# Compressed-branch key/value projections moved to split-precision matmuls, with the depthwise-convolution taps redistributed between engines

A Trainium2 kernel in Tile, reviewed for correctness before it was run.

## The reference

~~~python
import math
import jax, jax.numpy as jnp
from jax import lax
import numpy as np
D_MODEL = 1024
BATCH = 1
SEQ = 256
DEPTH = 1
MEM_LEN = 256
HEAD_DIM = 64
N_HEADS = D_MODEL // HEAD_DIM
N_KV_GROUPS = 4
HEADS_PER_GROUP = N_HEADS // N_KV_GROUPS
CMP_BLOCK = 32
CMP_STRIDE = 16
SEL_BLOCK = 64
SEL_TOP_N = 16
WINDOW = 512
Q_BLOCK = 128
SEL_Q_CHUNK = 16
CONV_CH = D_MODEL
CONV_WIDTH = 31
X_HEADS = 4
X_HEAD_DIM = D_MODEL // X_HEADS
D_FF = int(math.ceil(8 * D_MODEL / 3 / 256)) * 256
REL_BUCKETS = 32
REL_MAX_DIST = 128
EPS = 1e-6
SPLIT_SIZES = (
    2 * CONV_CH,
    N_HEADS * HEAD_DIM,
    N_KV_GROUPS * HEAD_DIM,
    N_KV_GROUPS * HEAD_DIM,
    N_KV_GROUPS * HEAD_DIM,
    N_KV_GROUPS * HEAD_DIM,
    N_KV_GROUPS * HEAD_DIM,
    N_KV_GROUPS * HEAD_DIM,
    3 * N_HEADS,
    D_MODEL,
    D_MODEL,
)
N_IN = sum(SPLIT_SIZES)
SPLIT_POINTS = tuple(int(v) for v in np.cumsum(SPLIT_SIZES)[:-1])
kernel_name = "hybrid_conformer_nsa_block"
def rms_norm(x, g):
    xf = x.astype(jnp.float32)
    y = xf * lax.rsqrt(jnp.mean(xf * xf, axis=-1, keepdims=True) + EPS)
    return (y * g.astype(jnp.float32)).astype(x.dtype)
def layer_norm(x, g, b):
    xf = x.astype(jnp.float32)
    mu = jnp.mean(xf, axis=-1, keepdims=True)
    xc = xf - mu
    y = xc * lax.rsqrt(jnp.mean(xc * xc, axis=-1, keepdims=True) + EPS)
    return (y * g.astype(jnp.float32) + b.astype(jnp.float32)).astype(x.dtype)
def t5_bucket(dist):
    n = jnp.maximum(dist, 0)
    max_exact = REL_BUCKETS // 2
    nf = jnp.maximum(n, 1).astype(jnp.float32)
    large = max_exact + (jnp.log(nf / max_exact) / math.log(REL_MAX_DIST / max_exact)
                         * (REL_BUCKETS - max_exact)).astype(jnp.int32)
    large = jnp.minimum(large, REL_BUCKETS - 1)
    return jnp.where(n < max_exact, n, large)
def masked_softmax(s, mask):
    s = jnp.where(mask, s, -1e30)
    m = jnp.max(s, axis=-1, keepdims=True)
    p = jnp.where(mask, jnp.exp(s - m), 0.0)
    return p / jnp.maximum(jnp.sum(p, axis=-1, keepdims=True), 1e-30)
def conv_module(u, dw_w, dw_b, ln_g, ln_b, pw_w):
    a, gt = jnp.split(u, 2, axis=-1)
    v = a * jax.nn.sigmoid(gt)
    v = lax.conv_general_dilated(
        v, dw_w[:, None, :], window_strides=(1,),
        padding=((CONV_WIDTH - 1, 0),),
        dimension_numbers=("NWC", "WIO", "NWC"),
        feature_group_count=CONV_CH) + dw_b
    v = jax.nn.silu(layer_norm(v, ln_g, ln_b))
    return v @ pw_w
def compress_blocks(blocks, pos, w1, w2):
    z = blocks + pos[None, None, :, None, :]
    z = jnp.einsum("bnlgd,lde->bnge", z, w1)
    return jax.nn.silu(z) @ w2
def nsa_attention(q, kc, vc, ks, vs, kw, vw, gate_logits, cmp_pos, cmp_w1, cmp_w2, rel_bias):
    B, S = q.shape[0], q.shape[1]
    G, R, Dh = N_KV_GROUPS, HEADS_PER_GROUP, HEAD_DIM
    scale = 1.0 / math.sqrt(Dh)
    qg = q.reshape(B, S, G, R, Dh)
    t = jnp.arange(S)
    n_cmp = (S - CMP_BLOCK) // CMP_STRIDE + 1
    cidx = np.arange(n_cmp)[:, None] * CMP_STRIDE + np.arange(CMP_BLOCK)[None, :]
    k_cmp = compress_blocks(kc[:, cidx], cmp_pos[0], cmp_w1[0], cmp_w2[0])
    v_cmp = compress_blocks(vc[:, cidx], cmp_pos[1], cmp_w1[1], cmp_w2[1])
    c_end = jnp.arange(n_cmp) * CMP_STRIDE + CMP_BLOCK - 1
    dist_c = t[:, None] - c_end[None, :]
    bias_c = rel_bias[t5_bucket(dist_c)].reshape(S, n_cmp, G, R).transpose(2, 3, 0, 1)
    s_c = jnp.einsum("bsgrd,bngd->bgrsn", qg, k_cmp).astype(jnp.float32) * scale + bias_c
    p_cmp = masked_softmax(s_c, dist_c >= 0)
    o_cmp = jnp.einsum("bgrsn,bngd->bsgrd", p_cmp.astype(v_cmp.dtype), v_cmp)
    n_sel = S // SEL_BLOCK
    top_n = min(SEL_TOP_N, n_sel)
    jj = np.arange(n_cmp)[:, None] * CMP_STRIDE
    mm0 = np.arange(n_sel)[None, :] * SEL_BLOCK
    overlap = ((jj < mm0 + SEL_BLOCK) & (jj + CMP_BLOCK > mm0)).astype(np.float32)
    imp = jnp.einsum("bgrsn,nm->bsgm", p_cmp, jnp.asarray(overlap))
    blk_t = (t // SEL_BLOCK)[:, None]
    mm = jnp.arange(n_sel)[None, :]
    forced = (mm == 0) | (mm == blk_t) | (mm == blk_t - 1)
    valid = mm <= blk_t
    score = jnp.where(forced[None, :, None, :], jnp.inf,
                      jnp.where(valid[None, :, None, :], imp, -jnp.inf))
    _, sel_idx = lax.top_k(score, top_n)
    ksg = ks.reshape(B, n_sel, SEL_BLOCK, G, Dh).transpose(0, 3, 1, 2, 4)
    vsg = vs.reshape(B, n_sel, SEL_BLOCK, G, Dh).transpose(0, 3, 1, 2, 4)
    bias_g = rel_bias.reshape(REL_BUCKETS, G, R)
    nc = S // SEL_Q_CHUNK
    q_ch = qg.reshape(B, nc, SEL_Q_CHUNK, G, R, Dh).swapaxes(0, 1)
    i_ch = sel_idx.reshape(B, nc, SEL_Q_CHUNK, G, top_n).swapaxes(0, 1)
    starts = jnp.arange(nc) * SEL_Q_CHUNK
    b_ix = jnp.arange(B)[:, None, None, None]
    g_ix = jnp.arange(G)[None, None, :, None]
    n_keys = top_n * SEL_BLOCK
    def sel_chunk(args):
        qc, ic, st = args
        kg = ksg[b_ix, g_ix, ic].reshape(B, SEL_Q_CHUNK, G, n_keys, Dh)
        vg = vsg[b_ix, g_ix, ic].reshape(B, SEL_Q_CHUNK, G, n_keys, Dh)
        kpos = (ic[..., None] * SEL_BLOCK + jnp.arange(SEL_BLOCK)).reshape(B, SEL_Q_CHUNK, G, n_keys)
        tq = st + jnp.arange(SEL_Q_CHUNK)
        dist = tq[None, :, None, None] - kpos
        bias = bias_g[t5_bucket(dist), g_ix]
        s = jnp.einsum("bqgrd,bqgkd->bqgrk", qc, kg).astype(jnp.float32) * scale \
            + bias.swapaxes(-1, -2)
        p = masked_softmax(s, (dist >= 0)[:, :, :, None, :])
        return jnp.einsum("bqgrk,bqgkd->bqgrd", p.astype(vg.dtype), vg)
    o_slc = lax.map(sel_chunk, (q_ch, i_ch, starts)).swapaxes(0, 1).reshape(B, S, G, R, Dh)
    nq = S // Q_BLOCK
    kwp = jnp.pad(kw, ((0, 0), (WINDOW, 0), (0, 0), (0, 0)))
    vwp = jnp.pad(vw, ((0, 0), (WINDOW, 0), (0, 0), (0, 0)))
    q_bl = qg.reshape(B, nq, Q_BLOCK, G, R, Dh).swapaxes(0, 1)
    def win_block(args):
        qb, i = args
        start = i * Q_BLOCK
        kb = lax.dynamic_slice_in_dim(kwp, start, Q_BLOCK + WINDOW, axis=1)
        vb = lax.dynamic_slice_in_dim(vwp, start, Q_BLOCK + WINDOW, axis=1)
        tq = start + jnp.arange(Q_BLOCK)
        kpos = start - WINDOW + jnp.arange(Q_BLOCK + WINDOW)
        dist = tq[:, None] - kpos[None, :]
        mask = (dist >= 0) & (dist < WINDOW) & (kpos[None, :] >= 0)
        bias = rel_bias[t5_bucket(dist)].reshape(Q_BLOCK, Q_BLOCK + WINDOW, G, R).transpose(2, 3, 0, 1)
        s = jnp.einsum("bqgrd,bkgd->bgrqk", qb, kb).astype(jnp.float32) * scale + bias
        p = masked_softmax(s, mask)
        return jnp.einsum("bgrqk,bkgd->bqgrd", p.astype(vb.dtype), vb)
    o_win = lax.map(win_block, (q_bl, jnp.arange(nq))).swapaxes(0, 1).reshape(B, S, G, R, Dh)
    g = jax.nn.sigmoid(gate_logits).reshape(B, S, 3, G, R, 1)
    o = g[:, :, 0] * o_cmp + g[:, :, 1] * o_slc + g[:, :, 2] * o_win
    return o.reshape(B, S, N_HEADS * HEAD_DIM)
def hybrid_mixer(h, w_in, conv_dw_w, conv_dw_b, conv_ln_g, conv_ln_b, conv_pw_w,
                 cmp_pos, cmp_w1, cmp_w2, w_out, rel_bias):
    B, S = h.shape[0], h.shape[1]
    (u_conv, q, kc, vc, ks, vs, kw, vw, g_nsa_heads, g_conv, g_attn) = jnp.split(
        h @ w_in, SPLIT_POINTS, axis=-1)
    kv_shape = (B, S, N_KV_GROUPS, HEAD_DIM)
    conv_out = conv_module(u_conv, conv_dw_w, conv_dw_b, conv_ln_g, conv_ln_b, conv_pw_w)
    nsa_out = nsa_attention(
        q.reshape(B, S, N_HEADS, HEAD_DIM),
        kc.reshape(kv_shape), vc.reshape(kv_shape), ks.reshape(kv_shape),
        vs.reshape(kv_shape), kw.reshape(kv_shape), vw.reshape(kv_shape),
        g_nsa_heads.reshape(B, S, 3, N_HEADS), cmp_pos, cmp_w1, cmp_w2, rel_bias)
    y = jax.nn.sigmoid(g_conv) * conv_out + jax.nn.sigmoid(g_attn) * nsa_out
    return y @ w_out
def cross_attention(h, mem, wq, wkv, wo):
    B, S = h.shape[0], h.shape[1]
    M = mem.shape[1]
    q = (h @ wq).reshape(B, S, X_HEADS, X_HEAD_DIM)
    k, v = jnp.split(mem @ wkv, 2, axis=-1)
    k = k.reshape(B, M, X_HEADS, X_HEAD_DIM)
    v = v.reshape(B, M, X_HEADS, X_HEAD_DIM)
    s = jnp.einsum("bshd,bmhd->bhsm", q, k).astype(jnp.float32) / math.sqrt(X_HEAD_DIM)
    p = jax.nn.softmax(s, axis=-1).astype(v.dtype)
    o = jnp.einsum("bhsm,bmhd->bshd", p, v).reshape(B, S, X_HEADS * X_HEAD_DIM)
    return o @ wo
def swiglu(h, w_in, w_out):
    a, b = jnp.split(h @ w_in, 2, axis=-1)
    return (jax.nn.silu(a) * b) @ w_out
def setup_inputs(seed: int = 0) -> dict:
    key = jax.random.key(seed)
    ks = jax.random.split(key, 24)
    f32 = jnp.float32
    def nrm(k, shape, scale):
        return jax.random.normal(k, shape, f32) * scale
    def gain(k, shape):
        return 1.0 + 0.02 * jax.random.normal(k, shape, f32)
    return {
        "x": jax.random.normal(ks[0], (BATCH, SEQ, D_MODEL), f32),
        "mem": jax.random.normal(ks[1], (BATCH, MEM_LEN, D_MODEL), f32),
        "norm_mix_g": gain(ks[2], (DEPTH, D_MODEL)),
        "w_in": nrm(ks[3], (DEPTH, D_MODEL, N_IN), D_MODEL ** -0.5),
        "conv_dw_w": nrm(ks[4], (DEPTH, CONV_WIDTH, CONV_CH), CONV_WIDTH ** -0.5),
        "conv_dw_b": nrm(ks[5], (DEPTH, CONV_CH), 0.02),
        "conv_ln_g": gain(ks[6], (DEPTH, CONV_CH)),
        "conv_ln_b": nrm(ks[7], (DEPTH, CONV_CH), 0.02),
        "conv_pw_w": nrm(ks[8], (DEPTH, CONV_CH, D_MODEL), CONV_CH ** -0.5),
        "cmp_pos": nrm(ks[9], (DEPTH, 2, CMP_BLOCK, HEAD_DIM), 0.1),
        "cmp_w1": nrm(ks[10], (DEPTH, 2, CMP_BLOCK, HEAD_DIM, HEAD_DIM), (CMP_BLOCK * HEAD_DIM) ** -0.5),
        "cmp_w2": nrm(ks[11], (DEPTH, 2, HEAD_DIM, HEAD_DIM), HEAD_DIM ** -0.5),
        "w_out": nrm(ks[12], (DEPTH, D_MODEL, D_MODEL), D_MODEL ** -0.5),
        "norm_x_g": gain(ks[13], (DEPTH, D_MODEL)),
        "xq_w": nrm(ks[14], (DEPTH, D_MODEL, X_HEADS * X_HEAD_DIM), D_MODEL ** -0.5),
        "xkv_w": nrm(ks[15], (DEPTH, D_MODEL, 2 * X_HEADS * X_HEAD_DIM), D_MODEL ** -0.5),
        "xo_w": nrm(ks[16], (DEPTH, X_HEADS * X_HEAD_DIM, D_MODEL), (X_HEADS * X_HEAD_DIM) ** -0.5),
        "norm_ffn_g": gain(ks[17], (DEPTH, D_MODEL)),
        "ffn_in_w": nrm(ks[18], (DEPTH, D_MODEL, 2 * D_FF), D_MODEL ** -0.5),
        "ffn_out_w": nrm(ks[19], (DEPTH, D_FF, D_MODEL), D_FF ** -0.5),
        "rel_bias": nrm(ks[20], (REL_BUCKETS, N_HEADS), 0.5),
        "final_norm_g": gain(ks[21], (D_MODEL,)),
    }
def reference(x, mem, norm_mix_g, w_in, conv_dw_w, conv_dw_b, conv_ln_g, conv_ln_b,
              conv_pw_w, cmp_pos, cmp_w1, cmp_w2, w_out, norm_x_g, xq_w, xkv_w, xo_w,
              norm_ffn_g, ffn_in_w, ffn_out_w, rel_bias, final_norm_g):
    for l in range(DEPTH):
        h = rms_norm(x, norm_mix_g[l])
        x = x + hybrid_mixer(h, w_in[l], conv_dw_w[l], conv_dw_b[l], conv_ln_g[l], conv_ln_b[l],
                             conv_pw_w[l], cmp_pos[l], cmp_w1[l], cmp_w2[l], w_out[l], rel_bias)
        h = rms_norm(x, norm_x_g[l])
        x = x + cross_attention(h, mem, xq_w[l], xkv_w[l], xo_w[l])
        h = rms_norm(x, norm_ffn_g[l])
        x = x + swiglu(h, ffn_in_w[l], ffn_out_w[l])
    return rms_norm(x, final_norm_g)
_drawn_inputs = setup_inputs
def setup_inputs(seed=0):
    import zlib
    import numpy as np
    out = dict(_drawn_inputs(seed))
    spreads = {}
    factors = {'norm_mix_g': 6.244,
     'conv_dw_b': 11.177,
     'conv_ln_g': 20.724,
     'conv_ln_b': 21.775,
     'cmp_pos': 3.526,
     'norm_x_g': 142.515,
     'norm_ffn_g': 11.169,
     'final_norm_g': 20.835}
    for name, (base, spread) in spreads.items():
        noise = np.random.default_rng([zlib.crc32(name.encode()), seed]).standard_normal(out[name].shape)
        drawn = base * np.exp(spread * noise) if base else spread * noise
        out[name] = __import__('jax').numpy.asarray(drawn.astype(out[name].dtype))
    for name, factor in factors.items():
        out[name] = (out[name] * factor).astype(out[name].dtype)
    return out
~~~

## The kernel before

This version passed the check below.

Parts that the change does not touch are left out, as marked.

~~~python
import math
from contextlib import ExitStack
from itertools import chain
import concourse.bass as bass
import concourse.tile as tile
from concourse import mybir
from concourse._compat import with_exitstack
F32 = mybir.dt.float32
F32R = mybir.dt.float32r
AF = mybir.ActivationFunctionType
ALU = mybir.AluOpType
AX = mybir.AxisListType
P = 128
D = 1024
S = 256
NB = D // P
HEADS = 16
GROUPS = 4
HD = 64
TAPS = 31
PAD = TAPS - 1
D_FF = 2816
NF = D_FF // P
BUCKETS = 32
MAX_DIST = 128
EPS = 1e-6
BIG = 1e30
NCMP = 15
MIX = 6
FIRST_G, LAST_G = 21, 12
FIRST, PERIODS, AFTER, LEFT = 6, (6, 7, 5, 5, 6, 5, 4, 2), 2, 2
WARM = 10
FAST, STEPS = 7, (7, 0, 1, 2, 8, 3, 4, 5, 6)
CHUNKS = (
    [f"k{j}" for j in range(4)] + [f"u{j}" for j in range(8)]
    + ["kc", "vc"] + [f"q{j}" for j in range(4)] + ["ks", "kw", "vs", "vw"]
    + [f"ga{j}" for j in range(4)] + [f"gc{j}" for j in range(4)]
    + [f"pw{j}" for j in range(4)] + [f"wo{j}" for j in range(4)]
    + [f"xq{j}" for j in range(4)] + [f"v{j}" for j in range(4)]
    + [f"xo{j}" for j in range(4)] + [f"f{j}" for j in range(NF)]
)
CHUNK_AT = {n: i for i, n in enumerate(CHUNKS)}
PP_GMIX, PP_GX, PP_GF, PP_GO, PP_LG, PP_LB, PP_DB = (NB * i for i in range(7))
PP_DW = 7 * NB
PP_POS = PP_DW + NB * TAPS
PP_W2K = PP_POS + 32
PP_W2V = PP_W2K + P
PP_END = PP_W2V + HD
CP_ID, CP_CM, CP_HM = 0, P, P + 2
CP_GS = CP_HM + 8
CP_END = CP_GS + 3 * HEADS
def _buckets():
    half = BUCKETS // 2
    ratio = MAX_DIST // half
    res = []
    for n in range(S):
        if n < half:
            res.append(n)
            continue
        b = half
        while b < BUCKETS - 1 and n ** half >= half ** half * ratio ** (b + 1 - half):
            b += 1
        res.append(b)
    return res
def _groups():
    far = [S - 1 - (16 * n + 31) for n in range(16)]
    rows = [(_buckets()[d] + 1 if d >= 0 else 0) + 1 for d in far]
    groups, n = [], 0
    while n < 16:
        m = n
        while m < 16 and sum(rows[n:m + 1]) <= P:
            m += 1
        groups.append(list(range(n, m)))
        n = m
    return rows, groups
CROWS, CGROUPS = _groups()
RT_CB = 512
RT_END = RT_CB + 16 * HEADS
@with_exitstack
def tile_hybrid_block(
    ctx: ExitStack,
    tc: tile.TileContext,
    xt: bass.AP,
    memt: bass.AP,
    wst: bass.AP,
    wgn: bass.AP,
    wfo: bass.AP,
    gfo: bass.AP,
    w1: bass.AP,
    pp: bass.AP,
    cp: bass.AP,
    rel: bass.AP,
    cb: bass.AP,
    out: bass.AP,
):
    nc = tc.nc
    PSUM = bass.MemoryType.PSUM
    sb = ctx.enter_context(tc.tile_pool(name="sb", bufs=1))
    mmp = ctx.enter_context(tc.tile_pool(name="mmp", bufs=2, space=PSUM))
    axp = ctx.enter_context(tc.tile_pool(name="axp", bufs=1, space=PSUM))
    drp = ctx.enter_context(tc.tile_pool(name="drp", bufs=1, space=bass.MemoryType.DRAM))
    def long(name, slot, shape=(P, NB, S), dt=F32):
        return sb.tile(list(shape), dt, tag=f"L{slot}", name=name)
    def longs(names, slots, dt=F32R):
        return [long(n, i, dt=dt) for n, i in zip(names, slots)]
    def twin(name, dt=F32R, at=0):
        t = sb.tile([P, 2 * NB * S + 128], dt, tag="LL", name=name)[:, at:at + 2 * NB * S].rearrange("p (c k s) -> p c k s", c=2, k=NB)
        return t, t[:, 0], t[:, 1]
    def small(name, shape, dt=F32, tag=None, bufs=1):
        return sb.tile(shape, dt, tag=tag or name, name=name, bufs=bufs)
    def bank(name):
        four.append(0)
        if "s" in four[0] and len(four) % 2:
            return axp.tile([P, 2, S], F32, tag="s", name=name, bufs=2)
        return mmp.tile([P, 2, S], F32, tag="mm", name=name)
    four = ["s"]
    def aux(name, shape, tag, bufs):
        return axp.tile(shape, F32, tag=tag, name=name, bufs=bufs)
# ... lines 119 to 134 left out
    def split(w, shape, name):
# ... lines 136 to 143 left out
        n = 2 if name == "k1_0" else shape[1]
        with behind(*first.get(name, ())):
            copies = [nc.scalar.activation(hi[:, at:at + n], w[:, at:at + n], AF.Copy) for at in range(0, shape[1], n)]
            for at in range(0, shape[1], n):
                low = nc.vector.tensor_tensor(out=lo[:, at:at + n], in0=w[:, at:at + n], in1=f(hi[:, at:at + n]), op=ALU.subtract)
        splits[name] = copies[-1], low
        return hi, lo
    first, splits, apart = {}, {}, {}
    aparts = {}
    def set_apart(name, tag, low=None):
        pair = []
        def hi():
            pair.append(sb.tile([P, 1024 + 64 if low else 2 * 1024 + 112], F32R, tag=tag, name=f"{name}h"))
            return pair[0][:, 0:1024 + 64]
        def lo():
            if low:
                return sb.tile([P, 1024 + 112], F32R, tag=low, name=f"{name}l")[:, 112:]
            return pair[0][:, 1024 + 112:]
        apart[name], aparts[name] = hi, lo
    set_apart("k3_0", "L14", "L10")
    set_apart("xq1_0", "LL")
    set_apart("xq2_0", "LL")
    set_apart("xo0_1", "LL")
    set_apart("ks_0", "L11", "L13")
    set_apart("f2_0", "L9", "L0")
    def behind(*marks):
        stack = ExitStack()
        for m in marks:
            stack.enter_context(tc.issue_after(m.ins))
        return stack
    loads, held = {}, {}
    def ahead(name, slot, pieces=(4, 4)):
        w = held[name] = long(f"{name}w", slot, (P, NB, 256))
        at = 0
        for n in pieces:
            nc.sync.dma_start(w[:, at:at + n], wst[CHUNK_AT[name]][:, at:at + n])
            at += n
    def raw(name, i):
        if name in held:
            return held[name][:, 4 * i:4 * i + 4]
        w = small(f"{name}_{i}", [P, 4, 256], tag="w", bufs=4)
        loads[f"{name}_{i}"] = nc.sync.dma_start(w, wst[CHUNK_AT[name]][:, 4 * i:4 * i + 4])
        return w
    def halved(name, i):
        return split(raw(name, i), [P, 4, 256], f"{name}_{i}")
    def half(src, name):
        if name in held:
            w = held[name]
        else:
            w = small(name, list(src.shape), tag="w", bufs=4)
        nc.sync.dma_start(w, src)
        return split(w, list(src.shape), name)
    def product(o, wh, wl, xh, xl, start, stop):
        nc.tensor.matmul(o, lhsT=wh, rhs=xh, start=start, stop=False)
        nc.tensor.matmul(o, lhsT=wh, rhs=xl, start=False, stop=False)
        nc.tensor.matmul(o, lhsT=wl, rhs=xh, start=False, stop=stop)
    last = []
    def in_line():
        return behind(*last)
    def rows(ps, w, x, i, nat=False, line=True):
        for row, (wi, xi) in enumerate(((0, 0), (0, 1), (1, 0))):
            for b in range(2):
                cs = slice(b * P, b * P + P)
                for k in range(4):
                    kb = 4 * i + k
                    lhsT, rhs = (x[xi][:, kb, cs], w[wi][:, k]) if nat else (w[wi][:, k, cs], x[xi][:, kb])
                    with in_line() if line else ExitStack():
                        mm = nc.tensor.matmul(ps[:, b], lhsT=lhsT, rhs=rhs, start=row + b + kb == 0, stop=kb == NB - 1 and row == 2 and b == 1)
            if line:
                last[:] = [mm]
            yield
    def sweep(*args, **kw):
        for _ in rows(*args, **kw):
            pass
    in_order = CHUNKS[CHUNK_AT["ks"]:CHUNK_AT["pw0"]]
    def gemm(name, x, nat=False):
        ps = bank(f"ps_{name}")
        for i in range(2):
            sweep(ps, halved(name, i), x, i, nat, name in in_order)
        return ps
    def gemm_nat(name, x):
        return gemm(name, x, True)
    def whole(name, x):
        ps = bank(f"ps_{name}")
        for i in range(2):
            w = raw(name, i)
            for k in range(4):
                kb = 4 * i + k
                for b in range(2):
                    cs = slice(b * P, b * P + P)
                    mm = nc.tensor.matmul(ps[:, b], lhsT=w[:, k, cs], rhs=x[:, kb], start=kb + b == 0, stop=kb == NB - 1 and b == 1)
        last[:] = [mm]
        return ps
    def by_halves(names, x):
        pss = [mmp.tile([P, 2, S], F32, tag="mm", name=f"ps_{n}") if j < 2 else aux(f"ps_{n}", [P, 2, S], "s", 2)
               for j, n in enumerate(names)]
        for i in range(2):
            for n, ps in zip(names, pss):
                sweep(ps, halved(n, i), x, i, line=False)
                if i:
                    yield n, ps
    def part(hi, lo, src):
        copy = nc.scalar.activation(hi, src, AF.Copy)
        low = nc.vector.tensor_tensor(out=lo, in0=src, in1=f(hi), op=ALU.subtract)
        return copy, low
    def folded(a, eng):
        n = a.shape[1]
        while n > 1:
            n //= 2
            eng.tensor_tensor(out=a[:, 0:n], in0=a[:, 0:n], in1=a[:, n:2 * n], op=ALU.add)
        return a[:, 0]
    def newton(v, name):
        I32 = mybir.dt.int32
        g, t = (small(f"{c}_{name}", [P, 2]) for c in ("nr", "nt"))
        nc.vector.tensor_scalar(out=t.bitcast(I32), in0=v.bitcast(I32), scalar1=1, scalar2=None, op0=ALU.arith_shift_right)
        nc.vector.tensor_scalar(out=g.bitcast(I32), in0=t.bitcast(I32), scalar1=-1.0, scalar2=float(0x5F3759DF), op0=ALU.mult,
                                op1=ALU.add)
        for _ in range(4):
            nc.gpsimd.tensor_tensor(out=t, in0=g, in1=g, op=ALU.mult)
            nc.gpsimd.tensor_tensor(out=t, in0=t, in1=v, op=ALU.mult)
            nc.gpsimd.tensor_scalar(out=t, in0=t, scalar1=-0.5, scalar2=1.5, op0=ALU.mult, op1=ALU.add)
            nc.gpsimd.tensor_tensor(out=g, in0=g, in1=t, op=ALU.mult)
        return g
    def rnorm(sq, name, scale=1.0, tag="o"):
        ps = aux(f"rn_{name}", [P, 2, 2], tag, 1)
        sqs = sq if isinstance(sq, list) else [sq]
        for i, sq in enumerate(sqs):
            for tb in range(2):
                nc.tensor.matmul(ps[:, tb], lhsT=sq[:, tb * P:tb * P + P], rhs=ones[:, 0:2], start=i + tb == 0,
                                 stop=i == len(sqs) - 1 and tb == 1)
        r = small(f"r_{name}", [P, 2], tag="rnat", bufs=2)
        if name == "l":
            nc.vector.tensor_scalar(out=r, in0=ps[:, :, 0], scalar1=EPS, scalar2=None, op0=ALU.add)
            return newton(r, name)
        root = nc.scalar.activation(r, ps[:, :, 0], AF.Sqrt, scale=scale, bias=eps256 if scale != 1.0 else eps1)
        first[name] = root, nc.vector.reciprocal(r, r)
        return r
    def spread(r, name, tag="o"):
        ps = aux(f"sp_{name}", [P, S], tag, 1)
        for tb in range(2):
            nc.tensor.matmul(ps[:, tb * P:tb * P + P], lhsT=r[:, tb:tb + 1].to_broadcast([P, P]), rhs=ident,
                             start=True, stop=True)
        return ps
    warm = aux("warm", [P, P], "o", 1)
    for _ in range(WARM):
        nc.tensor.matmul(warm, lhsT=ones, rhs=ones, start=True, stop=True)
    memh, meml, hh, hl, kxh, kxl = longs(("memh", "meml", "hh", "hl", "kxh", "kxl"), range(6))
    mem, h = (memh, meml), (hh, hl)
    mem_t, hf = longs(("mem_t", "hf"), (6, 9), F32)
    _, xt_t, sq = twin("xtsq", F32)
    w = held["k0"] = long("k0w", 10, (P, NB, 256))
    for at in range(0, NB, 2):
        eng = nc.sync if at == 4 else nc.scalar
        eng.dma_start(mem_t[:, at:at + 2], memt[:, at:at + 2])
        nc.sync.dma_start(w[:, at:at + 2], wst[CHUNK_AT["k0"]][:, at:at + 2])
    ahead("k1", 14, (2, 2, 4))
    for i in range(2):
        nc.sync.dma_start(xt_t[:, 4 * i:4 * i + 4], xt[:, 4 * i:4 * i + 4])
    nc.sync.dma_start(cpt, cp)
    nc.sync.dma_start(ppt, pp)
    for name, slot in (("k2", 12), ("k3", 11), ("u0", 13)):
        ahead(name, slot)
    roots(0)
    small("gap", [P, 16])
    def kx(j):
        ps = gemm(f"k{j}", mem) if j else whole("k0", mem_t)
        with behind(*first["x3"] if j > 1 else ()):
            part(kxh[:, 2 * j:2 * j + 2], kxl[:, 2 * j:2 * j + 2], ps[:])
    kx(0)
    for i in range(2):
        hs = slice(4 * i, 4 * i + 4)
        part(memh[:, hs], meml[:, hs], mem_t[:, hs])
    kx(1)
    for i in range(2):
        hs = slice(4 * i, 4 * i + 4)
        nc.scalar.activation(sq[:, hs], xt_t[:, hs], AF.Square)
    for n in (4, 2):
        nc.vector.tensor_tensor(out=sq[:, 0:n], in0=sq[:, 0:n], in1=sq[:, n:2 * n], op=ALU.add)
    r1 = spread(rnorm([sq[:, 0], sq[:, 1]], "1"), "1")
    first["k2_1"] = first["1"]
    for i in range(4):
        hs = slice(2 * i, 2 * i + 2)
        for kb in (2 * i, 2 * i + 1):
            vec = nc.vector.scalar_tensor_tensor(out=hf[:, kb], in0=xt_t[:, kb], scalar=col(PP_GMIX, kb),
                                                 in1=r1, op0=ALU.mult, op1=ALU.mult)
        first[f"x{i}"] = part(hh[:, hs], hl[:, hs], hf[:, hs])
        if i == 2:
            first["k3_1"] = first["x0"][0], vec
    for name, i in (("u0_0", 2), ("u0_1", 3), ("u1_0", 3), ("u1_1", 3)):
        first[name] = first[f"x{i}"]
    for j in range(2, 4):
        kx(j)
    vp = [small(f"vt{j}", [P, 2, PAD + S], tag="vt", bufs=4) for j in range(NB // 2)]
    vt = [vp[j // 2][:, j % 2] for j in range(NB)]
    for j in range(NB // 2):
        nc.vector.memset(vp[j][:, :, :PAD], 0.0)
    yt = long("yt", 6)
    def taps_v(j, ts, out):
        acc = [aux(f"yp{j + i}", [P, S], "pt", 2) for i in range(2)]
        for t in ts:
            for i in range(2):
                k = j + i
                v, w = vt[k][:, t:t + S], col(PP_DW + TAPS * k, t)
                if t == ts[0]:
                    nc.vector.tensor_scalar(out=acc[i], in0=v, scalar1=w, scalar2=col(PP_DB, k) if t == 0 else 0.0,
                                            op0=ALU.mult, op1=ALU.add)
                else:
                    nc.vector.scalar_tensor_tensor(out=out[:, i] if t == ts[-1] else acc[i], in0=v, scalar=w,
                                                   in1=acc[i], op0=ALU.mult, op1=ALU.add)
                yield
    def taps_g(j, ts):
        y = yt[:, j:j + 2]
        for t in ts:
            pr = y if t == 0 else small(f"vw{j}_{t}", [P, 2, S], tag="vw", bufs=4)
            for i in range(2):
                v, w = vt[j + i][:, t:t + S], col(PP_DW + TAPS * (j + i), t)
                if t % MIX == MIX - 1:
                    nc.gpsimd.tensor_scalar(out=pr[:, i], in0=v, scalar1=w, scalar2=0.0, op0=ALU.mult, op1=ALU.add)
                else:
                    nc.scalar.activation(pr[:, i], v, AF.Identity, scale=w, bias=col(PP_DB, j + i) if t == 0 else 0.0)
            if t > 0:
                nc.gpsimd.tensor_tensor(out=y, in0=y, in1=pr, op=ALU.add)
            yield
    def joined(j, other):
        nc.gpsimd.tensor_tensor(out=yt[:, j:j + 2], in0=yt[:, j:j + 2], in1=other, op=ALU.add)
        yield
    part01, part67 = (small(n, [P, 2, S], tag="pr", bufs=4) for n in ("part01", "part67"))
    taps = range(TAPS)
    on_v = chain(taps_v(0, taps[FIRST_G:], part01), taps_v(2, taps, yt[:, 2:4]), taps_v(6, taps[LAST_G:], part67))
    on_g = chain(taps_g(0, taps[:FIRST_G]), joined(0, part01), taps_g(6, taps[:LAST_G]), taps_g(4, taps), joined(6, part67))
    def convolve(n_v, n_g, *marks):
        here = tc.cur_priority
        tc.cur_priority = here + 1500
        with behind(*marks):
            for _ in range(n_v):
                next(on_v, None)
            for _ in range(n_g):
                next(on_g, None)
        tc.cur_priority = here
    small("gap2", [P, 32])
    for j in range(NB):
        ps = gemm(f"u{j}", h)
        sg = small(f"sg{j}", [P, S], tag="sg", bufs=3)
        act = nc.scalar.activation(sg, ps[:, 1], AF.Sigmoid)
        vec = nc.vector.tensor_tensor(out=vt[j][:, PAD:], in0=ps[:, 0], in1=sg, op=ALU.mult)
        convolve((0, 4, 6, 6, 8, 8, 10, 12)[j], (0, 2, 3, 3, 4, 4, 4, 4)[j], act, vec)
    with behind(loads["u5_1"]):
        ahead("vc", 10)
    tables = long("tables", 12, (P, RT_END + len(CGROUPS) * S))
    relt, cbt = tables[:, 0:RT_END], tables[:, RT_END:].rearrange("p (i q) -> p i q", q=S)
    with behind(loads["u6_1"]):
        nc.sync.dma_start(relt, rel)
        nc.sync.dma_start(cbt, cb)
    rel_ps = aux("rel_ps", [P, 384], "s", 2)
    nc.tensor.matmul(rel_ps, lhsT=relt[:, 0:P], rhs=relt[:, P:512],
                     start=True, stop=True)
    nsc = small("nsc", [P, 2, HEADS, 16])
    cb_ps = aux("cb_ps", [P, 2, 16, HEADS], "s", 2)
    for qb in range(2):
        for i, ns in enumerate(CGROUPS):
            n0, n1 = ns[0], ns[-1] + 1
            nc.tensor.matmul(cb_ps[:, qb, n0:n1].rearrange("p n h -> p (n h)"), lhsT=cbt[:, i, qb * P:qb * P + P],
                             rhs=relt[:, RT_CB + 16 * n0:RT_CB + 16 * n1], start=True, stop=True)
    nc.scalar.activation(nsc, cb_ps.rearrange("p q n h -> p q h n"), AF.Copy)
    rel_sb = small("rel_sb", [HEADS, 384], tag="pr", bufs=4)
    nc.scalar.activation(rel_sb, rel_ps[:HEADS], AF.Copy)
    line = drp.tile([HEADS, 8, 384], F32, name="line")
    nc.sync.dma_start(line, rel_sb.unsqueeze(1).to_broadcast([HEADS, 8, 384]))
    row = line[:]
    def bias_of(hp):
        t = small(f"nb{hp}", [P, 2, S], tag="nb", bufs=2)
        for k in range(2):
            nc.sync.dma_start(t[:, k], bass.AP(tensor=row.tensor, offset=row.offset + 8 * 384 * (2 * hp + k) + P - 1,
                                               ap=[[384 - 16, 8], [-1, 16], [1, S]]))
        return t
    w1t = long("w1t", 14, (P, 2, 16, HD))
    with behind(loads["u7_1"]):
        nc.sync.dma_start(w1t, w1)
    zz = small("zz", [P, 2, 4 * 64], tag="pr", bufs=4)
    nc.vector.memset(zz, 0.0)
    kvt = long("kvt", 11, (P, 2, GROUPS, S))
    zins = long("zins", 13, (P, 2, 16, GROUPS, 16))
    for kv, name in enumerate(("kc", "vc")):
        ps = whole(name, hf)
        kc = kvt[:, kv]
        nc.scalar.activation(kc[0:64, 0::2, :], ps[0:64], AF.Copy)
        nc.scalar.activation(kc[64:128, 0::2, 0:S - 1], ps[0:64, :, 1:S], AF.Copy)
        nc.scalar.activation(kc[0:64, 1::2, :], ps[64:128], AF.Copy)
        act = nc.scalar.activation(kc[64:128, 1::2, 0:S - 1], ps[64:128, :, 1:S], AF.Copy)
        zin = zins[:, kv]
        nc.vector.memset(zin[:, :, :, NCMP:], 0.0)
        view = kc
        vec = nc.vector.tensor_tensor(
            out=zin[:, :, :, 0:NCMP],
            in0=bass.AP(tensor=view.tensor, offset=view.offset,
                        ap=[list(view.ap[0]), [2, 16], [S, GROUPS], [16, NCMP]]),
            in1=ppt[:, PP_POS + 16 * kv:PP_POS + 16 * kv + 16].unsqueeze(2).unsqueeze(3).to_broadcast(
                [P, 16, GROUPS, NCMP]), op=ALU.add)
        convolve(14 - 2 * kv, 5, act, vec)
    kcp = small("kcp", [P, GROUPS, 2, 16], F32R)
    vcs = small("vcs", [P, 2, HD], tag="sg", bufs=3)
    vals = long("vals", 12, (P, 2, HEADS * HD))
    vcm = vals[:, 0].rearrange("p (h d) -> p h d", h=HEADS)
    vst = vals[:, 1].rearrange("p (t b c) -> p t b c", t=2, b=2)
    def hidden():
        z_ps = aux("z_ps", [P, 64], "o", 1)
        for l in range(16):
            for kv in range(2):
                nc.tensor.matmul(z_ps[HD * kv:HD * kv + HD], lhsT=w1t[:, kv, l], rhs=zins[:, kv, l].rearrange("p g n -> p (g n)"),
                                 start=l == 0, stop=l == 15)
        zs = small("zs", [P, 64], tag="zs", bufs=2)
        nc.scalar.activation(zs, z_ps, AF.Sigmoid)
        nc.vector.tensor_tensor(out=zz[:HD, 0, :64], in0=z_ps[:HD], in1=zs[:HD], op=ALU.mult)
        nc.vector.tensor_tensor(out=zs[HD:], in0=z_ps[HD:], in1=zs[HD:], op=ALU.mult)
        nc.vector.tensor_copy(
            zz[HD:, 1].rearrange("p (g r n) -> p g r n", g=GROUPS, r=4),
            zs[HD:].rearrange("p (g n) -> p g n", g=GROUPS).unsqueeze(2).to_broadcast([HD, GROUPS, 4, 16]))
    def compressed():
        kc_ps = aux("kc_ps", [P, GROUPS, 16], "s0", 1)
        nc.tensor.matmul(kc_ps, lhsT=ppt[:, PP_W2K:PP_W2K + P], rhs=zz[:, 0, :64].rearrange("p (g n) -> p g n", g=GROUPS),
                         start=True, stop=True)
        part(kcp[:, :, 0], kcp[:, :, 1], kc_ps[:])
        vc_ps = aux("vc_ps", [P, 2, HD], "o", 1)
        for i in range(2):
            nc.tensor.matmul(vc_ps[:, i], lhsT=zz[:, 1, i * P:i * P + P], rhs=ppt[:, PP_W2V:PP_W2V + HD],
                             start=True, stop=True)
        nc.scalar.activation(vcs, vc_ps, AF.Copy)
    qt = twin("qt")[1:]
    for j in range(4):
        ps = whole(f"q{j}", hf)
        q0, q1 = ([qt[j // 2][:, 4 * (j % 2) + 2 * b + k] for b in range(2)] for k in range(2))
        for b in range(2):
            nc.scalar.activation(q0[b][0:64], ps[0:64, b], AF.Copy, scale=-0.125)
            act = nc.scalar.activation(q1[b][64:128], ps[64:128, b], AF.Copy, scale=-0.125)
        for b in range(2):
            nc.vector.scalar_tensor_tensor(out=q0[b][64:128], in0=ps[0:64, b], scalar=-0.125, in1=f(q0[b][0:64]),
                                           op0=ALU.mult, op1=ALU.subtract)
            vec = nc.vector.scalar_tensor_tensor(out=q1[b][0:64], in0=ps[64:128, b], scalar=-0.125, in1=f(q1[b][64:128]),
                                                 op0=ALU.mult, op1=ALU.subtract)
        convolve((12, 11, 8, 0)[j], 5, act, vec)
        with behind(*last):
            if j == 0:
                hidden()
            elif j == 2:
                compressed()
    kdh, kdl = (long(n, i, (P, GROUPS, 2, S), F32R) for n, i in (("kdh", 10), ("kdl", 14)))
    for br, name in enumerate(("ks", "kw")):
        ps = gemm(name, h)
        for lo, g in ((0, 0), (64, 1)):
            for to in (lo, 64 - lo):
                act = nc.scalar.activation(kdh[to:to + 64, g::2, br], ps[lo:lo + 64], AF.Copy)
        for lo, g in ((0, 0), (64, 1)):
            for to in (lo, 64 - lo):
                vec = nc.vector.tensor_tensor(out=kdl[to:to + 64, g::2, br], in0=ps[lo:lo + 64],
                                              in1=f(kdh[lo:lo + 64, g::2, br]), op=ALU.subtract)
        convolve(0, 3, act, vec)
    for br, name in enumerate(("vs", "vw")):
        ps = gemm_nat(name, h)
        act = nc.scalar.activation(vst[:, :, br], ps, AF.Copy)
        convolve(2 * TAPS * br, 3 - 3 * br, act, splits[name + "_1"][1])
    ng = 3 * HEADS
    wg = small("wg", [P, NB, 64])
    nc.sync.dma_start(wg, wgn)
    g_ps = aux("g_ps", [P, S], "s0", 1)
    for kb in range(NB):
        nc.tensor.matmul(g_ps[64 * (kb % 2):64 * (kb % 2) + 64], lhsT=wg[:, kb], rhs=hf[:, kb], start=kb < 2, stop=kb >= NB - 2)
    sgn = small("sgn", [P, S], tag="sg", bufs=3)
    igd = small("igd", [P, HEADS, 2, 2])
    igc = small("igc", [P, 2, HEADS])
    convolve(0, 2, nc.scalar.activation(sgn, g_ps, AF.Copy))
    sga, sgc = longs(("sga", "sgc"), (11, 13), F32)
    ysum = small("ysum", [P, 2, S], tag="vw", bufs=4)
# ... lines 516 to 570 left out
    nc.vector.reciprocal(igc, sgt[:, :, 0:HEADS])
    vec = nc.vector.reciprocal(igd.rearrange("p h t b -> p t b h"),
                               sgt[:, :, HEADS:3 * HEADS].rearrange("p t (b h) -> p t b h", b=2))
    hm = cpt[:, CP_HM:CP_HM + 8].unsqueeze(2).to_broadcast([P, 8, HD])
    with behind(vec):
        for i in range(2):
            nc.vector.tensor_tensor(out=vcm[:, 8 * i:8 * i + 8], in0=vcs[:, i].unsqueeze(1).to_broadcast([P, 8, HD]), in1=hm,
                                    op=ALU.mult)
    convolve(0, TAPS, splits["ga1_0"][0])
    four[0] = ""
    mark = gate(2, few)
    for _ in few:
        pass
    def compressed_weights(*marks):
        mc = small("mc", [P, 2, HEADS])
        with behind(*marks, mins_of[1]):
            nc.vector.tensor_reduce(out=mc, in_=nsc, axis=AX.X, op=ALU.min)
            nc.vector.tensor_tensor(out=nsc, in0=nsc, in1=mc.unsqueeze(3).to_broadcast([P, 2, HEADS, 16]), op=ALU.subtract)
            with behind(copies[0]):
                nc.scalar.activation(nsc, nsc, AF.Exp, scale=-1.0)
            nc.vector.tensor_reduce(out=sumc, in_=nsc, axis=AX.X, op=ALU.add)
# ... lines 592 to 597 left out
    def scores(hp):
# ... lines 599 to 621 left out
        for k, hd in enumerate(heads_of(hp)):
            p1.append(small(f"p1_{hd}", [P, 2, S], tag="pr", bufs=4))
            for br in range(2):
                with behind(red):
                    low = nc.vector.tensor_tensor_reduce(out=p1[k][:, br], in0=s1s[k][:, br], in1=nbp[:, k], scale=1.0, scalar=3e38,
                                                   op0=ALU.add, op1=ALU.min, accum_out=mins[:, hd, 1, br:br + 1])
# ... lines 628 to 631 left out
    def weights(hp, p0, p1, *late):
        exp = []
        for qb in range(2):
            for k, hd in enumerate(heads_of(hp)):
                for br in range(2):
                    t = p1[k][:, br] if qb else p0[:, k, br]
                    with behind(*late) if qb else ExitStack():
                        exp.append(nc.scalar.activation(t, t, AF.Exp, scale=-1.0, bias=mins[:, hd, qb, br:br + 1],
                                                        accum_out=sums[:, hd, qb, br:br + 1]))
# ... lines 641 to 691 left out
    late = gate(3)
    with behind(mark):
        exp = weights(0, *p[0], late)
    vxh, vxl = (long(n, i, (P, 2, D), F32R) for n, i in (("vxh", 2), ("vxl", 3)))
# ... lines 696 to 715 left out
    for hp, n in enumerate(PERIODS):
        if hp < 7:
            p.append(scores(hp + 1))
            with behind(*copies[-3:]):
                weights(hp + 1, *p[hp + 1])
        if hp == 2:
# ... lines 722 to 727 left out
            nc.scalar.activation(pct.rearrange("p i q -> p (i q)"), pc_ps.rearrange("p i q -> p (i q)"), AF.Copy)
        with behind(*last):
            if hp == 3:
                total = rnorm(total, "l")
# ... lines 732 to 747 left out
        if hp == 1:
            with behind(*last, *copies[-3:]):
                total = layer_norm_squares(total)
        rest(AFTER)
    rest(LEFT)
    last_o = output(3, turns)
    def pw(j):
        js = slice(2 * j, 2 * j + 2)
        nc.vector.tensor_tensor(out=sgc[:, js], in0=gemm(f"pw{j}", (zh, zl)), in1=sgc[:, js], op=ALU.mult)
    def silu_and_gate(first_mark, gate_mark):
        marks = [first_mark]
        for j in range(0, NB, 2):
            js = slice(j, j + 2)
            with behind(*marks[-2:]):
                for k in (j, j + 1):
                    nc.scalar.activation(yt[:, k], yt[:, k], AF.Silu, scale=col(PP_LG, k), bias=col(PP_LB, k))
                marks.append(part(zh[:, js], zl[:, js], yt[:, js])[0])
        with behind(marks[-1], gate_mark):
            nc.scalar.activation(sga[:, 6:8], sga[:, 6:8], AF.Sigmoid)
            gated(3, last_o)
# ... lines 768 to 780 left out
    def residual(products, xin, gain, name, slots):
# ... lines 782 to 784 left out
        for j, (n, ps) in enumerate(products):
# ... lines 786 to 790 left out
            for b in range(2):
                k = 2 * j + b
                act = nc.scalar.activation(gh[:, k], xo[:, k], AF.Copy, scale=col(gain, k))
                vec = nc.vector.scalar_tensor_tensor(out=gl[:, k], in0=xo[:, k], scalar=col(gain, k), in1=f(gh[:, k]),
                                               op0=ALU.mult, op1=ALU.subtract)
                marks = act, vec
            if name == "1":
                nc.scalar.activation(s2, xo[:, js], AF.Square)
# ... lines 799 to 806 left out
    xr = long("xr", 9)
    with behind(loads["pw3_1"]):
        nc.sync.dma_start(xr, xt)
    x1, xg, acc1 = residual(by_halves([f"wo{j}" for j in range(4)], (yh, yl)), xr, PP_GX, "1", (0, 1, 6))
# ... lines 811 to 820 left out
    def cross_queries(j):
        ps = pss[j] if j < 2 else gemm(f"xq{j}", xg)
        queries[j] = [small(f"xq{c}{j}", [P, 2 * S + 48], F32R, tag="vt", bufs=4)[:, 48:].rearrange("p (d s) -> p d s", d=2) for c in "hl"]
        marks = part(queries[j][0][:], queries[j][1][:], ps[:])
# ... lines 825 to 880 left out
    def later_half(names, x):
        pss = [bank(f"ps_{n}") if j < 2 else aux(f"ps_{n}", [P, 2, S], "s", 2) for j, n in enumerate(names)]
        parts = {}
        for n, ps in zip(names, pss):
            for i in range(2):
                parts[n, i] = halved(n, i)
                if i == 0 or n == names[-1]:
                    with behind(*tail_mark) if n == names[0] else ExitStack():
                        sweep(ps, parts[n, i], x, i, line=False)
            if n == names[2]:
                for ks in ((0, 1), (2, 3)):
                    for m, qs in zip(names[:3], pss):
                        for row, (wi, xi) in enumerate(((0, 0), (0, 1), (1, 0))):
                            for b in range(2):
                                cs = slice(b * P, b * P + P)
                                for k in ks:
                                    nc.tensor.matmul(qs[:, b], lhsT=parts[m, 1][wi][:, k, cs], rhs=x[xi][:, 4 + k], start=False,
                                                     stop=k == 3 and row == 2 and b == 1)
                        if ks[1] == 3:
                            yield m, qs
        yield names[-1], pss[-1]
# ... lines 902 to 951 left out
    for j in range(NF):
        ps = gemm(f"f{j}", fgs)
        ab = small(f"ab{j}", [P, 2, S], tag="pr", bufs=4)
        nc.vector.tensor_tensor(out=ab, in0=ps, in1=rf.unsqueeze(1).to_broadcast([P, 2, S]), op=ALU.mult)
# ... lines 956 to 996 left out
    def fast_step(i):
# ... lines 998 to 1012 left out
        if not shared:
            shared[:] = ([mmp.tile([P, 512], F32, tag="mm", name=f"fos{n}") for n in range(2)]
# ... lines 1015 to 1058 left out
    for c in range(2):
        for tb in range(2):
            last_one = c == 1 and tb == 1
            for cs in (slice(0, 256), slice(256, 512)) if last_one else (wide,):
                to = None if not last_one else p7 if cs.start else p5
                with behind(*done[-1:] if last_one else ()):
                    for i in ends:
                        mm = plain(c, tb, rest[i], i, stop=i == ends[-1], cs=cs, to=to)
# ... lines 1067 to 1081 left out
            if c == 1 and tb == 0:
# ... lines 1083 to 1085 left out
                to_dram(nc.sync, 0, 0)
    with behind(mark, mean1):
        nc.vector.tensor_scalar(out=x3[:, 0, 1], in0=x3[:, 0, 1], scalar1=r0, scalar2=None, op0=ALU.mult)
    to_dram(nc.sync, 0, 1)
# ... lines 1090 to 1095 left out
_OUTS = [((S, D), "float32")]
def kernel(**inputs):
    import numpy as _np
    import concourse.bacc as _bacc
    import concourse.tile as _tile
    from concourse import mybir as _mybir
    from concourse.bass_utils import run_bass_kernel_spmd as _run
    x = {n: _np.asarray(v) for n, v in inputs.items()}
    def rows(w):
# ... lines 1105 to 1118 left out
    for j in range(8):
        src[f"u{j}"] = two(win, P * j, D + P * j)
    for i, n in enumerate(("kc", "vc", "ks", "vs", "kw", "vw")):
        src[n] = win[:, :, 3072 + 256 * i:3328 + 256 * i]
    for j in range(NF):
        src[f"f{j}"] = two(fin, P * j, D_FF + P * j)
    wst = _np.stack([src[n] for n in CHUNKS])
    fo = rows(x["ffn_out_w"][0])
    wfo = _np.stack([fo[:, :, 512 * c:512 * c + 512] for c in range(2)])
# ... lines 1128 to 1176 left out
    for name, a in ins.items():
        a = _np.ascontiguousarray(a)
        arrays[f"in_{name}_dram"] = a
        args.append(nc.dram_tensor(f"in_{name}_dram", a.shape, _mybir.dt.from_np(a.dtype), kind="ExternalInput").ap())
    for i, (shape, dtype) in enumerate(_OUTS):
        dt = _mybir.dt.from_np(_np.dtype(dtype))
        args.append(nc.dram_tensor(f"out_{i}_dram", shape, dt, kind="ExternalOutput").ap())
# ... lines 1184 to 1189 left out
~~~

## The change

The `kc` and `vc` projections stop using plain fp32 matmuls on `hf` and use the hi/lo float32r `gemm` on `h`, as the neighbouring projections do. The early load of `vc` into slot 10 is dropped, and both projections join the in-line matmul order. Convolution work is rebalanced to match: pair 6/7 runs 18 taps on the ScalarE/GpSimd side and 13 on VectorE. The join of that pair is placed inside the taps of pair 4/5 by `islice(fourth, JOIN)`, so the remaining pair-4 taps follow it. The per-projection quotas for `kc` and `vc` become 9 and 4.

~~~diff
--- before.py
+++ after.py
@@ -1,7 +1,7 @@
 import math
 from contextlib import ExitStack
-from itertools import chain
+from itertools import chain, islice
 import concourse.bass as bass
 import concourse.tile as tile
 from concourse import mybir
 from concourse._compat import with_exitstack
@@ -26,9 +26,9 @@
 EPS = 1e-6
 BIG = 1e30
 NCMP = 15
 MIX = 6
-FIRST_G, LAST_G = 21, 12
+FIRST_G, LAST_G, JOIN = 21, 18, 20
 FIRST, PERIODS, AFTER, LEFT = 6, (6, 7, 5, 5, 6, 5, 4, 2), 2, 2
 WARM = 10
 FAST, STEPS = 7, (7, 0, 1, 2, 8, 3, 4, 5, 6)
 CHUNKS = (
@@ -214,9 +214,9 @@
             yield
     def sweep(*args, **kw):
         for _ in rows(*args, **kw):
             pass
-    in_order = CHUNKS[CHUNK_AT["ks"]:CHUNK_AT["pw0"]]
+    in_order = ["kc", "vc"] + CHUNKS[CHUNK_AT["ks"]:CHUNK_AT["pw0"]]
     def gemm(name, x, nat=False):
         ps = bank(f"ps_{name}")
         for i in range(2):
             sweep(ps, halved(name, i), x, i, nat, name in in_order)
@@ -369,9 +369,10 @@
         yield
     part01, part67 = (small(n, [P, 2, S], tag="pr", bufs=4) for n in ("part01", "part67"))
     taps = range(TAPS)
     on_v = chain(taps_v(0, taps[FIRST_G:], part01), taps_v(2, taps, yt[:, 2:4]), taps_v(6, taps[LAST_G:], part67))
-    on_g = chain(taps_g(0, taps[:FIRST_G]), joined(0, part01), taps_g(6, taps[:LAST_G]), taps_g(4, taps), joined(6, part67))
+    fourth = taps_g(4, taps)
+    on_g = chain(taps_g(0, taps[:FIRST_G]), joined(0, part01), taps_g(6, taps[:LAST_G]), islice(fourth, JOIN), joined(6, part67), fourth)
     def convolve(n_v, n_g, *marks):
         here = tc.cur_priority
         tc.cur_priority = here + 1500
         with behind(*marks):
@@ -386,10 +387,8 @@
         sg = small(f"sg{j}", [P, S], tag="sg", bufs=3)
         act = nc.scalar.activation(sg, ps[:, 1], AF.Sigmoid)
         vec = nc.vector.tensor_tensor(out=vt[j][:, PAD:], in0=ps[:, 0], in1=sg, op=ALU.mult)
         convolve((0, 4, 6, 6, 8, 8, 10, 12)[j], (0, 2, 3, 3, 4, 4, 4, 4)[j], act, vec)
-    with behind(loads["u5_1"]):
-        ahead("vc", 10)
     tables = long("tables", 12, (P, RT_END + len(CGROUPS) * S))
     relt, cbt = tables[:, 0:RT_END], tables[:, RT_END:].rearrange("p (i q) -> p i q", q=S)
     with behind(loads["u6_1"]):
         nc.sync.dma_start(relt, rel)
@@ -423,9 +422,9 @@
     nc.vector.memset(zz, 0.0)
     kvt = long("kvt", 11, (P, 2, GROUPS, S))
     zins = long("zins", 13, (P, 2, 16, GROUPS, 16))
     for kv, name in enumerate(("kc", "vc")):
-        ps = whole(name, hf)
+        ps = gemm(name, h)
         kc = kvt[:, kv]
         nc.scalar.activation(kc[0:64, 0::2, :], ps[0:64], AF.Copy)
         nc.scalar.activation(kc[64:128, 0::2, 0:S - 1], ps[0:64, :, 1:S], AF.Copy)
         nc.scalar.activation(kc[0:64, 1::2, :], ps[64:128], AF.Copy)
@@ -438,9 +437,9 @@
             in0=bass.AP(tensor=view.tensor, offset=view.offset,
                         ap=[list(view.ap[0]), [2, 16], [S, GROUPS], [16, NCMP]]),
             in1=ppt[:, PP_POS + 16 * kv:PP_POS + 16 * kv + 16].unsqueeze(2).unsqueeze(3).to_broadcast(
                 [P, 16, GROUPS, NCMP]), op=ALU.add)
-        convolve(14 - 2 * kv, 5, act, vec)
+        convolve(9, 4, act, vec)
     kcp = small("kcp", [P, GROUPS, 2, 16], F32R)
     vcs = small("vcs", [P, 2, HD], tag="sg", bufs=3)
     vals = long("vals", 12, (P, 2, HEADS * HD))
     vcm = vals[:, 0].rearrange("p (h d) -> p h d", h=HEADS)
~~~

## The check

The check is the build for the chip, then a run in the instruction-level simulator with its race detector on. The run must end, and the outputs must be finite and agree with the reference within bounds. The ways it can end:

A. it passes
B. a data race: two accesses to the same memory (SBUF, PSUM or DRAM) that nothing orders, a PSUM bank conflict among them
C. a semaphore race: a wait that different increments can meet, or an increment or clear that is not ordered with a wait and can change what the wait sees
D. deadlock or hang: instructions wait on each other for ever, whether the build finds the cycle, the simulator stops, or the run times out
E. NaN or inf turns up in an output or on the way
F. wrong values: finite, but they differ from the reference by more than the check allows
G. a read of memory that was never written or still holds another tile's data, or an access out of bounds
H. the build refuses the kernel: no space, an operand or instruction that the hardware rules do not allow, or a check of the builder such as low-precision accumulation
I. the chip stops the program with an error

## The review, before the run

**Highest risk: where `joined(6, part67)` falls in the trace.** `on_v` and `on_g` are Python generators advanced by fixed counts in `convolve`. Tile derives dependencies from traced order, so the VectorE write of `part67` must be traced before the GpSimd add that reads it.

Items in `on_v`:
- `taps_v(0, taps[21:])` yields 10·2 = 20.
- `taps_v(2, taps)` yields 62, for 82 so far.
- `taps_v(6, taps[18:], part67)` yields 13·2 = 26, for 108 in all.
- `part67` is written only through `out[:, i] if t == ts[-1]`, which is calls 107 and 108.

Items in `on_g`:
- 21 taps, then `joined(0, part01)` as call 22.
- 18 taps of pair 6, calls 23 to 40.
- `islice(fourth, 20)`, calls 41 to 60.
- `joined(6, part67)` is call 61.

Quotas consumed, as (v, g):
- u loop: 54, 24.
- `convolve(9, 4, ...)` twice: 72, 32.
- q loop, `(12, 11, 8, 0)` and 5 each: 103, 52.
- ks and kw, `convolve(0, 3, ...)`: 103, 58.
- vs, `convolve(2 * TAPS * br, 3 - 3 * br, ...)` with br = 0: 103, 61.
- vw, br = 1: asks for 62 v items, which finishes 108, and no g item.

Call 61 of `on_g` is therefore made in the vs trip, with `on_v` at 103. At that point pair 6 has reached tap 28 for its first channel block only. No instruction traced so far has written `part67`; its two writes come in the vw trip.

The add `yt[:, 6:8] + part67` thus reads a tile that has no writer. The later VectorE writes can only be ordered after that read, as write-after-read. Neither `behind(*marks)` nor the raised `tc.cur_priority` can create the missing read-after-write edge.

Stale data does not rescue it. Tag `pr` has four buffers, and the tiles traced up to here are `part01`, `rel_sb`, `zz` and `part67`. The fourth slot has held nothing, so the bytes are unwritten (NaN in the simulator). Tile may also object because the tile has no slot before its first write.

In the old version the join was call 21+1+12+31+1 = 66. 63 g calls had been made by the end of vw, so it came after the writes. With `JOIN` = 21 it would be call 62, after vw.

**Checked and found safe:**
- `joined(0, part01)` is call 22, made in the u7 trip (calls 21 to 24). `part01` was finished by v call 20 in the u4 trip.
- `islice` stops without consuming an extra item, so `fourth` resumes at tap 20 and no tap is lost or repeated.
- Pair 6 covers taps 0–17 on g and 18–30 on v. The bias enters once, at t = 0; the v part starts with 0.0.
- `vt[6]` and `vt[7]` are written before any pair-6 tap: g call 23 is in the u7 trip, after its `vt` write, and v call 83 is in the q loop.
- Slot L10: without `ahead("vc", 10)`, `raw` streams `vc` through tag `w` like its neighbours. `loads["u6_1"]` and `loads["u7_1"]` still exist.
- PSUM: `whole` and `gemm` each call `bank` once, so the alternation of `mm` and `s` banks is unchanged.
- Accumulation: `rows` sets `start` only on the first matmul in the bank and `stop` on the last. This suits the clearing of a whole bank's written bits that the Trainium skill's PSUM page describes.
- `kc`/`vc` layout: `rows` without `nat` gives the same `[P, 2, S]` result as `whole`, so the shifted copies still fit.
- Precision: three hi/lo products are what q's neighbours already use. All four selection blocks are kept, so no top-k choice can flip.
- In-line order: the new `behind(*last)` edges point backwards in traced order, so by themselves they close no cycle.

**Least trust:** `JOIN = 20` against the vs/vw quotas. The join is one g item too early.

The failure should appear as a read of a never-written tile. If the tools let it through, NaN would spread through `yt` into the layer norm.

Chances: A 4%, B 2%, C 1%, D 7%, E 14%, F 3%, G 60%, H 8%, I 1%.

Forecast: G.

## The result

The version read memory that it had not written, or went out of bounds.

~~~text
RuntimeError: Attempt to read data for sbuf tensor part67_365 (id: 44) accessed memory that's uninitialized
~~~

## The repair

A later version passed the same check. Against the failing version:

~~~diff
--- before.py
+++ after.py
@@ -21,19 +21,19 @@
 PAD = TAPS - 1
 D_FF = 2816
 NF = D_FF // P
 BUCKETS = 32
 MAX_DIST = 128
 EPS = 1e-6
 BIG = 1e30
 NCMP = 15
 MIX = 6
-FIRST_G, LAST_G, JOIN = 21, 18, 20
+FIRST_G, LAST_G, JOIN = 21, 18, 25
 FIRST, PERIODS, AFTER, LEFT = 6, (6, 7, 5, 5, 6, 5, 4, 2), 2, 2
 WARM = 10
 FAST, STEPS = 7, (7, 0, 1, 2, 8, 3, 4, 5, 6)
 CHUNKS = (
     [f"k{j}" for j in range(4)] + [f"u{j}" for j in range(8)]
     + ["kc", "vc"] + [f"q{j}" for j in range(4)] + ["ks", "kw", "vs", "vw"]
     + [f"ga{j}" for j in range(4)] + [f"gc{j}" for j in range(4)]
     + [f"pw{j}" for j in range(4)] + [f"wo{j}" for j in range(4)]
     + [f"xq{j}" for j in range(4)] + [f"v{j}" for j in range(4)]
~~~

## Why

**The fault.** `taps_v` and `taps_g` are Python generators. An instruction exists for Tile only once `convolve` has called `next` often enough, so the count of calls decides which access is traced first. After its allocation only two places in the printed lines touch `part67`: `taps_v(6, taps[LAST_G:], part67)` writes it, and `joined(6, part67)` reads it.

*The writer, in `on_v`.* `taps_v` yields once per channel block, so twice per tap.
- `taps_v(0, taps[21:])` gives 20 items and `taps_v(2, taps)` gives 62, which makes 82.
- `taps_v(6, taps[18:])` gives 26, so the chain ends at 108.
- The result goes to `out[:, i]` only `if t == ts[-1]`, which is items 107 and 108. Every earlier tap goes to the PSUM accumulator `acc[i]`.

*The reader, in `on_g`.* `taps_g` yields once per tap.
- There are 21 taps, one join, 18 taps, then 20 taps from `islice(fourth, JOIN)`, which makes 60.
- `joined(6, part67)` is item 61.

*Calls made, as (v, g).*
- The u loop brings (54, 24).
- The two `convolve(9, 4, act, vec)` calls bring (72, 32).
- The q loop brings (103, 52).
- ks and kw bring (103, 58).
- For vs, `convolve(2 * TAPS * br, 3 - 3 * br, ...)` is (0, 3), which brings (103, 61).
- For vw it is (62, 0). That runs `on_v` to its end at 108, and `on_g` stays at 61.

The join is thus the last item of the vs trip, and the two writes of `part67` come one trip later, in vw. The GpSimd add is traced with no writer before it, so it has no producer to wait for. The writes can only be ordered after it. It reads a tile that nothing has filled, and the simulator stops with `sbuf tensor part67_365 (id: 44) accessed memory that's uninitialized`.

**How the change brought this about.** In the passing version the join was item 21 + 1 + 12 + 31 + 1 = 66, and 63 g calls had been made by the end of vw. Six more taps for pair 6 on this side moved the join back by 6. Placing it after 20 of pair 4's 31 taps moved it forward by 11, to 61. The smaller kc/vc quotas lowered the calls made by the end of vw from 63 to 61.

**The repair.** Its one line sets `JOIN` to 25, so the join becomes item 21 + 1 + 18 + 25 + 1 = 66. The vw trip still ends at g call 61, and there items 107 and 108 are already traced. The join therefore follows both writes in traced order and depends on them. This cures the fault: the join adds finished sums, and no check is bypassed.

By the same count, any `JOIN` from 21 upward puts the join after vw (not run, except 25).

All the other edits stand unaltered in the repaired version, which passed: `gemm(name, h)` for kc and vc, the longer `in_order`, the dropped `ahead("vc", 10)`, the new quotas, and `LAST_G` at 18. None of them is a fault in itself, though `LAST_G` and the quotas enter the sum that `JOIN` has to satisfy.

**Not settled.** The message names the tile and not the reading instruction. That the reader is `joined(6, part67)` rests on its being the only reader in the printed lines. How Tile gave a slot to a tile whose first traced access was a read is not shown.

## On a chip

The fault would do harm on a chip: the add would put whatever bytes lie in `part67`'s slot into `yt[:, 6:8]`, and taps 18 to 30 of those two channel blocks would never be added. This rests on the code's traced order, since the later writes have no reader left in the printed lines. What bytes the slot would hold is not shown.

## The review in hindsight

The review was right in both letter and cause. The deciding step was to count both generator chains against the quotas of `convolve`, trip by trip. It found that "Call 61 of `on_g` is therefore made in the vs trip, with `on_v` at 103", while the writes of `part67` are calls 107 and 108 in the vw trip.

Doing the same count for the passing version (join at 66, 63 calls made by the end of vw) showed that the earlier margin was real and that the change had consumed it. The remark that `JOIN` = 21 would already clear vw fits the repair, which moves only that constant.

It also closed the more conspicuous edits as safe: the switch to `gemm`, the longer `in_order` and the dropped early load. The repaired version keeps all of them and passes.

## What to carry to other kernels

When instructions are emitted by generators advanced in fixed quotas, the traced order is set by arithmetic. After any change to a chain's order, its lengths or a quota, count again the item number of each write and of the read that needs it, and compare them at every call site. Tile's own tracking makes a read wait for a write that was traced before it; a read traced before its writer does not wait for that write, and meets older data or, as here, unwritten memory. The conspicuous part of a change may be sound while one scheduling constant is off by a single step, as by the count above it was here.
